# A change to a kernel

A Trainium2 kernel in raw Bass. Each change is traced through the code before it is run; then its result is given, and at the end why.

## The inputs

From the reference program:

~~~python
D_MODEL = 1024
BATCH = 1
SEQ = 256
DEPTH = 2
GRID_W = 64
CTX_LEN = 256
NORM_EPS = 1e-6
ROPE_BASE = 10000.0
DEEPNORM_ALPHA = (2.0 * DEPTH) ** 0.25
DEEPNORM_BETA = (8.0 * DEPTH) ** -0.25
MLA_HEADS = 8
MLA_Q_LORA = 256
MLA_KV_LORA = 128
MLA_NOPE = 64
MLA_ROPE = 32
MLA_V = 64
MLA_SCALE = (MLA_NOPE + MLA_ROPE) ** -0.5
DN_HEADS = 8
DN_HEAD_DIM = 64
DN_WIDTH = DN_HEADS * DN_HEAD_DIM
DN_CONV = 5
DN_CHUNK = 64
GQA_HEADS = 8
GQA_KV_HEADS = 2
GQA_GROUP = GQA_HEADS // GQA_KV_HEADS
GQA_HEAD_DIM = 64
GQA_SCALE = GQA_HEAD_DIM ** -0.5
WINDOW = 128
Q_BLOCK = 128
N_EXPERTS = 64
TOP_K = 8
N_GROUPS = 8
TOPK_GROUPS = 4
EXPERT_DIM = 256
SHARED_DIM = 256
ROUTED_SCALE = 2.5
EXPERT_BLOCK = 128
IN_SIZES = (MLA_Q_LORA, MLA_KV_LORA, MLA_ROPE,
            3 * DN_WIDTH, 2 * DN_HEADS, 2 * DN_HEADS, DN_WIDTH,
            GQA_HEADS * GQA_HEAD_DIM, GQA_KV_HEADS * GQA_HEAD_DIM, GQA_KV_HEADS * GQA_HEAD_DIM,
            3 * D_MODEL)
D_IN = sum(IN_SIZES)
~~~

The reference program's inputs, by name, type and shape:

~~~text
x: float32 [1, 256, 1024]
c: float32 [1, 1024]
ctx: float32 [1, 256, 1024]
c_ctx: float32 [1024]
w_ada: float32 [2, 1024, 6144]
b_ada: float32 [2, 6144]
w_in: float32 [2, 1024, 6336]
mla_q_norm: float32 [2, 256]
mla_kv_norm: float32 [2, 128]
w_uq: float32 [2, 256, 768]
w_ukv: float32 [2, 128, 1024]
dn_conv: float32 [2, 5, 1536]
dn_a_log: float32 [2, 2, 8]
dn_dt_bias: float32 [2, 2, 8]
dn_norm: float32 [2, 64]
gqa_sink: float32 [2, 8]
w_o_mla: float32 [2, 512, 1024]
w_o_dn: float32 [2, 512, 1024]
w_o_gqa: float32 [2, 512, 1024]
w_out: float32 [2, 1024, 1024]
ln1_g: float32 [2, 1024]
ln1_b: float32 [2, 1024]
w_router: float32 [2, 1024, 64]
router_bias: float32 [2, 64]
w_exp_gate: float32 [2, 64, 1024, 256]
w_exp_up: float32 [2, 64, 1024, 256]
w_exp_down: float32 [2, 64, 256, 1024]
w_sh_gate: float32 [2, 1024, 256]
w_sh_up: float32 [2, 1024, 256]
w_sh_down: float32 [2, 256, 1024]
ln2_g: float32 [2, 1024]
ln2_b: float32 [2, 1024]
~~~

## The kernel

This version passes the check below. Parts that the changes do not touch are left out, as marked.

~~~python
from contextlib import ExitStack
import numpy as np
import concourse.bass as bass
from concourse import mybir
F32 = mybir.dt.float32
I32 = mybir.dt.int32
ALU = mybir.AluOpType
ACT = mybir.ActivationFunctionType
AX = mybir.AxisListType
P = 128
D = 1024
KT = D // P
DEPTH = 2
SEG = 256
T = 2 * SEG
# ... lines 16 to 20 left out
H = 8
# ... lines 22 to 28 left out
CH = 64
# ... lines 30 to 34 left out
SLOTS = 4
# ... lines 36 to 48 left out
ZCH = [(0, 0, 416), (1952, 416, 512), (2464, 928, 512), (2976, 1440, 288)]
# ... lines 50 to 54 left out
def constants():
# ... lines 56 to 108 left out
    at, cols = {}, 0
    for n, v in parts.items():
        at[n] = (cols, v.shape[1])
# ... lines 112 to 126 left out
def trunk(nc, a, out, depth=DEPTH):
    with ExitStack() as ctx:
        def sb(name, shape, dt=F32):
            return ctx.enter_context(nc.sbuf_tensor(name, shape, dt))
        shared = [ctx.enter_context(nc.semaphore(f"s_stage{i}")) for i in range(100)]
# ... lines 132 to 136 left out
        def own_sem(name):
            return ctx.enter_context(nc.semaphore(name))
        X = sb("X", [P, NT, D])
        UT = sb("UT", [P, KT, T])
# ... lines 141 to 152 left out
        PS = ctx.enter_context(nc.psum_tensor("PS", [P, 8, 512], F32))
# ... lines 154 to 181 left out
        s_wfree = own_sem("s_wfree")
# ... lines 183 to 195 left out
        for l in range(depth):
# ... lines 197 to 205 left out
            for b, nm in enumerate(("w_o_mla", "w_o_dn", "w_o_gqa")):
                for c in range(2):
                    g0 = C_GATES + b * D + c * 512
                    use(("gate", l, b, c), [(0, *by_k(a["w_in"][l, :, g0:g0 + 512], 512))])
# ... lines 210 to 217 left out
        count = [0, 0, 0]
        for n, moves in enumerate(plan):
            count[n % 3] += 16 * len(moves)
            ready.append(count[n % 3])
        def slot(key, off=0, *dims):
            base = RING[:, where[key] % 3, off:off + int(np.prod(dims))]
            return base.rearrange("p (k n) -> p k n", k=dims[0])
        def landed(pe, key):
            n = where[key]
            pe.wait_ge(s_slot[n % 3], ready[n])
        s_shared = [own_sem(f"s_shared{i}") for i in range(4)]
        ROUTER = AR[:, 0:KT * T].rearrange("p (k n) -> p k n", k=KT)[:, :, 0:NE]
        SHARED_GATE = UT[:, :, 0:FE]
        SHARED_UP = X[:, 0:2, :].rearrange("p t (a n) -> p (t a) n", n=FE)
# ... lines 232 to 245 left out
        def ada_product(e, chunk, b, off):
            w = slot(("ada", *chunk), 0, KT, 512)
# ... lines 248 to 274 left out
        def modulation(e, l, which, dst, s, segs):
            n = 0
            for i, w in enumerate(which):
                for g in segs:
                    e.dma_start(dst[:, g, i, :], mod_d[l, g:g + 1, w * D:(w + 1) * D].broadcast_to([P, D])).then_inc(s, 16)
                    n += 16
# ... lines 281 to 303 stand in the diff
                sem(f"s_u0_{x}") for x in ("c", "ct", "cs", "b", "ps", "ev", "rt", "mt", "tp", "te", "ted"))
            s_id, s_x = sem("s_u0_id"), [sem(f"s_u0_x{t}") for t in range(NT)]
            first_loads.update(ident=s_id, x=s_x)
            cr = SM[0:2 * KT, 64:64 + P]
            row = ar(16896, len(ADA_FIRST), P)
            def act(e, ch):
# ... lines 310 to 315 left out
                for t in range(NT):
                    e.wait_ge(s_tp, 2 * t + 1)
                    for k in range(4):
                        scale, shift = modulated(t, k)
                        m = e.activation(UT[:, k, t * P:(t + 1) * P], PS[:, 2 * t % 4, k * P:(k + 1) * P], ACT.Identity, bias=shift, scale=scale)
                    m.then_inc(s_te, 1)
            def pe(e):
                def turned(t):
                    e.wait_ge(s_x[t], 16)
                    for g in range(2):
# ... lines 326 to 328 left out
                        for k in range(4):
                            m = e.transpose(PS[:, n % 4, k * P:(k + 1) * P], X[:, t, (4 * g + k) * P:(4 * g + k + 1) * P], ident)
# ... lines 331 to 335 left out
                for i, chunk in enumerate(ADA_FIRST):
# ... lines 337 to 339 left out
                    landed(e, ("ada", *chunk))
# ... lines 341 to 344 left out
                    e.sem_inc(s_wfree, 1)
# ... lines 346 to 351 left out
            def dve(e, ch):
# ... lines 353 to 359 left out
                for t in range(NT):
                    e.wait_ge(s_tp, 2 * t + 2)
                    for k in range(4, 8):
                        scale, shift = modulated(t, k)
                        m = e.tensor_scalar(UT[:, k, t * P:(t + 1) * P], PS[:, (2 * t + 1) % 4, (k - 4) * P:(k - 3) * P], scale, shift, ALU.mult, ALU.add)
# ... lines 365 to 386 left out
        def stage_z(l, t0):
# ... lines 388 to 422 left out
            def act(e, ch):
                e.dma_start(gain[:, 0:256], a["mla_q_norm"][l:l + 1, :].broadcast_to([P, 256])).then_inc(s_g, 16)
                e.dma_start(gain[:, 256:384], a["mla_kv_norm"][l:l + 1, :].broadcast_to([P, 128])).then_inc(s_g, 16)
                def heads_out(i):
                    kind, t = jobs[i]
                    for g in range(2):
                        e.wait_ge(s_hp, 2 * i + g + 1)
                        dst = qT if kind == "q" else kTm
                        e.activation(dst[0:QK, 4 * g:4 * g + 4, t * P:(t + 1) * P],
                                     PS[0:QK, 4 + g, :].rearrange("p (h q) -> p h q", h=4), ACT.Copy, scale=MLA_SCALE if kind == "q" else 1.0).then_inc(s_he, 1)
                def products_out(i):
# ... lines 434 to 437 left out
                    for g in range(2):
                        e.wait_ge(s_pj, 2 * i + g + 1)
                        b = PS[:, 2 + g, :]
                        if kind == "q":
                            e.activation(o[:, 4 * g:4 * g + 4, :], b[:, 0:384].rearrange("p (h n) -> p h n", h=4), ACT.Copy).then_inc(s_pe_, 1)
                        else:
                            kv = b.rearrange("p (h n) -> p h n", h=4)
                            e.activation(o[:, 4 * g:4 * g + 4, 0:NOPE], kv[:, :, 0:NOPE], ACT.Copy)
                            e.activation(V[:, t, 256 * g:256 * (g + 1)].rearrange("p (h n) -> p h n", h=4), kv[:, :, NOPE:], ACT.Copy).then_inc(s_pe_, 1)
                for what, i in order:
                    if what == "z" and i % 2 == 0:
                        c, t, dst, n = items[i]
                        e.wait_ge(s_ps, i + 1)
                        e.activation(ZA[:, t, dst:dst + n], bank_of(i), ACT.Copy).then_inc(s_ea, 1)
# ... lines 452 to 454 left out
                    if what == "turn":
                        for t in range(NT):
                            e.wait_ge(s_tp, t + 1)
                            lo = 0 if t >= t0 else 2
                            e.activation(cT[:, lo:3, t * P:(t + 1) * P],
                                         PS[:, t % 2, lo * P:384].rearrange("p (k q) -> p k q", q=P), ACT.Copy).then_inc(s_te, 1)
# ... lines 461 to 509 left out
            def pe(e):
                def product(i):
# ... lines 512 to 523 left out
                    if i + 1 == len(items) or items[i + 1][0] != c:
                        e.wait_ge(s_ps, i + 1)
                        e.sem_inc(s_wfree, 1)
# ... lines 527 to 573 left out
                e.sem_inc(s_wfree, 1)
# ... lines 575 to 589 left out
        def stage_gqa(l, t0):
            s_sk, s_tp, s_te = (sem(f"s_gq_{x}") for x in ("sk", "tp", "te"))
            groups = [("k", t) for t in range(NT)] + [("q", t) for t in range(t0, NT)]
            def act(e, ch):
                e.dma_start(sm(0, H), a["gqa_sink"][l:l + 1, :].broadcast_to([P, H])).then_inc(s_sk, 16)
                for i, (kind, t) in enumerate(groups):
                    e.wait_ge(s_tp, i + 1)
                    if kind == "k":
                        e.activation(kT2[:, :, t * P:(t + 1) * P], PS[:, i % 4, 0:256].rearrange("p (g q) -> p g q", g=2), ACT.Copy).then_inc(s_te, 1)
                    else:
                        e.activation(qT[:, 0:4, t * P:(t + 1) * P], PS[:, i % 4, :].rearrange("p (g q) -> p g q", g=4), ACT.Copy, scale=GQA_SCALE).then_inc(s_te, 1)
# ... lines 601 to 610 left out
        def stage_attend(l, gqa, t0):
# ... lines 612 to 623 left out
            at = {}
            if l == 0:
                at = {s: 10 * int(gqa) + i for i, s in enumerate((2, 4, 6, 8, 9, 10, 12, 13, 14, 15))}
# ... lines 627 to 632 left out
            def pe(e):
# ... lines 634 to 676 left out
                for s in range(n + late + 1):
                    if s - 1 in at:
                        e.wait_ge(s_ap, at[s - 1] + 1)
                        e.sem_inc(s_wfree, 1)
                    if s in at:
                        chunk = ADA_LATER[at[s]]
                        landed(e, ("ada", *chunk))
                        if at[s]:
                            e.wait_ge(s_ae, at[s])
                        ada_product(e, chunk, 7, at[s] % 4 * P).then_inc(s_ap, 1)
# ... lines 687 to 697 left out
            def act(e, ch):
                for s in range(n + late + 1):
# ... lines 700 to 711 left out
                    if 0 <= p < n:
                        nk = keys(p) // P
                        for j in range(2):
# ... lines 715 to 718 left out
                            e.activation(PT[:, i % 4, 0:nk, :], PS[:, 4 + j, 0:nk * P].rearrange("p (k q) -> p k q", k=nk), ACT.Copy).then_inc(s_pt, 1)
                    p = s - late - 1
                    if p >= 0:
                        t, hp = steps[p]
                        e.wait_ge(s_pv, 2 * p + 2)
                        e.activation(dst[:, hp, t * P:(t + 1) * P], PS[:, 6, 0:P], ACT.Copy).then_inc(s_o, 1)
# ... lines 725 to 801 left out
        def stage_dn_prep(l, t0):
# ... lines 803 to 824 left out
            def act(e, ch):
# ... lines 826 to 865 left out
                for m in range(12 + 2):
                    if m >= 2:
                        i = m - 2
                        e.wait_ge(s_tp, i + 1)
                        e.activation(DT[:, tiles_of(i), i * P:(i + 1) * P], PS[:, 2 + i % 2, :].rearrange("p (t c) -> p t c", t=NT)[:, tiles_of(i)], ACT.Copy).then_inc(s_te, 1)
# ... lines 871 to 884 left out
                    if m == 12:
                        for i, (t, which) in enumerate(turns):
                            e.wait_ge(s_qp, i + 1)
                            dst = (qTd, kTd)[which]
                            e.activation(dst[:, :, t * P:(t + 1) * P], PS[:, 4 + i % 2, :].rearrange("p (j q) -> p j q", j=4), ACT.Copy).then_inc(s_qe, 1)
# ... lines 890 to 893 left out
                    if m < 12:
# ... lines 895 to 899 left out
                        e.activation(XC[:, m % 2, segs(m), 2:2 + SEG], PS[:, m % 2, :].rearrange("p (s n) -> p s n", s=2)[:, segs(m)], ACT.Copy).then_inc(s_xc, 1)
            def dve(e, ch):
# ... lines 902 to 933 left out
                def sums(t):
                    e.wait_ge(s_sq, t + 1)
                    e.tensor_reduce(ss[:, t, keyed(t)], sq[:, t % 2, :].rearrange("p (h n) -> p h n", n=HD)[:, keyed(t)], AX.X, ALU.add).then_inc(s_ss, 1)
# ... lines 937 to 975 left out
            def pe(e):
# ... lines 977 to 996 left out
                for m in range(12 + 1):
                    if m < 12:
                        key = ("dqkv", l, m // 4)
# ... lines 1000 to 1007 left out
                        if m % 4 == 3:
                            e.wait_ge(s_zp, m + 1)
                            e.sem_inc(s_wfree, 1)
# ... lines 1011 to 1036 left out
            def pool(e, ch):
# ... lines 1038 to 1046 left out
                for to, of in ((begs, beg), (egcs, egc)):
                    for d in range(2):
                        ch.run(e.tensor_copy(to[half(0), :, d], of[half(0), d]))
                        ch.run(e.tensor_copy(to[half(1), :, d], of[half(1), 1 - d]))
# ... lines 1051 to 1055 left out
                first = cst("nlvl0").rearrange("p (o n) -> p o n", o=1).broadcast_to([P, 2 * H, CH // 2])
                e.tensor_tensor(even(W0), even(A0), first, ALU.mult)
# ... lines 1058 to 1062 left out
        O_DN = ar(B0 + 6144, 4, T)
# ... lines 1064 to 1066 left out
        def stage_dn_scan(l, t0):
            nm = f"s_ds_"
            (s_m, s_gc, s_df, s_e, s_fa, s_fm, s_dt, s_kk, s_kq, s_qk, s_a, s_n, s_n0, s_jm, s_vk, s_vb, s_kg, s_tk, s_tq,
             s_ws, s_t, s_wt, s_vn, s_kv, s_o1, s_o2, s_S, s_od, s_S2) = (sem(nm + x) for x in (
                 "m", "gc", "df", "e", "fa", "fm", "dt", "kk", "kq", "qk", "a", "n", "n0", "jm", "vk", "vb", "kg", "tk", "tq",
                 "ws", "t", "wt", "vn", "kv", "o1", "o2", "S", "od", "S2"))
            s_r, s_tr, s_tc, s_x, s_xm, s_y = ([sem(f"{nm}{x}{g}") for g in range(2)] for x in ("r", "tr", "tc", "x", "xm", "y"))
# ... lines 1074 to 1094 left out
            begs, egcs = scan_start(l)[3:]
            XY, RT, VQ = (0, 2), 4, 6
            n = NT
# ... lines 1098 to 1104 stand in the diff
            def flat(v):
                return v.rearrange("p u j n -> p (u j) n")
            def every(v):
                return v.rearrange("p q u j n -> p (q u j) n")
            def bank(b):
# ... lines 1110 to 1114 left out
            def first(v, s):
# ... lines 1116 to 1137 left out
            def pe(e):
                rev, blk = cst("rev"), cst("blk")
                quads = [(u, c, c if u == 0 else 1 - c) for u in range(2) for c in range(2)]
                def decays(s):
# ... lines 1142 to 1144 left out
                    elif s:
# ... lines 1146 to 1149 left out
                def products(s, other):
                    for j in range(4):
                        for p in range(2):
                            for u, c, b in quads:
                                at = u * 256 + j * CH
                                m = e.matmul(PS[half(c), RT + p, at:at + CH], tokens(kTd, s, u, c, p, j), tokens(other, s, u, c, p, j), start=True, stop=True)
# ... lines 1156 to 1170 left out
                def turned(s):
                    if s + 1 < n:
                        e.wait_ge(s_df, 2 * (s + 1) + 2)
                    elif s - 1 in outs:
# ... lines 1175 to 1181 left out
                def level_x(s, v, g):
                    e.wait_ge(s_r[g], 6 * s + v)
# ... lines 1184 to 1196 left out
                def k_s(s, k):
# ... lines 1198 to 1204 left out
                    for T_, at in ((kTd, 0), (qTd, 256)):
                        if T_ is kTd or s in outs:
                            for j in range(4):
                                for u in range(2):
                                    c = k if u == 0 else 1 - k
                                    for p in range(2):
                                        m = e.matmul(PS[half(c), VQ + p, at + j * HD:at + (j + 1) * HD], tokens(T_, s, u, c, p, j), S[half(p), u, j, :], start=True, stop=True)
                    m.then_inc(s_ws, 1)
                def w_t(s, k):
                    e.wait_ge(s_t, 2 * s + k + 1)
                    if k == 0:
                        for g in range(2):
                            e.wait_ge(s_r[g], 6 * (s + 1))
# ... lines 1218 to 1223 left out
                def k_v(s, k):
# ... lines 1225 to 1233 left out
                def q_v(s, k, turn):
# ... lines 1235 to 1240 left out
                    elif k == 0:
# ... lines 1242 to 1244 left out
                            c = k if u == 0 else 1 - k
                            p = (c + turn) % 2
                            m = e.matmul(PS[half(c), VQ + p, 256 + j * HD:256 + (j + 1) * HD], QKD[s % 2][half(c), p, u, j, :], VN[half(c), p, j, :], start=True, stop=True)
# ... lines 1248 to 1267 stand in the diff
                            w_t(s - 1, v // 4)
                        if s and v in (2, 5):
                            k_v(s - 1, v // 5)
                            q_v(s - 1, v // 5, 0)
                        if s and v == 3:
                            k_s(s - 1, 1)
                        if s + 1 < n and v == 2:
                            decays(s + 1)
                        if v == 3:
# ... lines 1277 to 1287 stand in the diff
                    if k == 0:
                        keys_by_queries(n - 1)
                    gates("w_t", k)
                    w_t(n - 1, k)
                    gates("k_v", k)
                    k_v(n - 1, k)
# ... lines 1294 to 1301 stand in the diff
                    of = T_[:, :, BACK[s] * P:(BACK[s] + 1) * P].rearrange("p j (c n) -> p j c n", c=2)
                    return e.activation(to, of[:, :, :, ::-1], ACT.Copy)
                def turned_keys(s):
# ... lines 1305 to 1316 left out
                def other_half(s, v):
                    for g in range(2):
# ... lines 1319 to 1325 left out
                        for c in range(2):
                            m = e.activation(TC[g][half(1 - c)], W[half(c), g, 1], ACT.Copy)
                        m.then_inc(s_tc[g], 1)
                def v_new(s, k):
                    e.wait_ge(s_wt, 2 * s + k + 1)
                    e.activation(VN, steps(0), ACT.Copy).then_inc(s_vn, 1)
                e.sem_inc(s_e, 2)
                turned_keys(0)
                for s in range(n):
# ... lines 1335 to 1346 left out
                    e.activation(VK.rearrange("p t h n -> p t (h n)"), PS[:, RT:RT + 2, :], ACT.Copy).then_inc(s_vk, 1)
                    if s + 1 < n:
                        turned_keys(s + 1)
                    other_half(s, 4)
                    if s:
                        v_new(s - 1, 1)
# ... lines 1353 to 1362 stand in the diff
                    for u in range(2):
                        e.tensor_tensor(DD[:, :, u], PS[:, RT + u, :].rearrange("p (q j n) -> p q j n", q=2, j=4), per_parity(gc[:, u, s]), ALU.subtract).then_inc(s_df, 1)
                def gram_tiles(s):
                    e.wait_ge(s_kk, s + 1)
                    e.wait_ge(s_fm, s + 1)
                    for g in range(2):
                        a = flat(A[s % 2][:, g])
                        e.tensor_tensor(a, bank(RT + g), a, ALU.mult).then_inc(s_a, 1)
                    for g in range(2):
                        w = firsts(flat(W0[:, g]), 0)
                        e.tensor_tensor(w, firsts(bank(RT + g), 0), w, ALU.mult).then_inc(s_n, 1)
                    e.wait_ge(s_n, 2 * (s + 1))
                    w = firsts(every(W0), 0)
                    e.tensor_tensor(w, w, over_heads(first(cst("eye"), 0).rearrange("p a b -> p (a b)"), 2 * H), ALU.add).then_inc(s_n0, 1)
                def first_inverse(s):
# ... lines 1378 to 1380 left out
                    for g in range(2):
                        e.transpose(R[s % 2][:, g].rearrange("p u j n -> p (u j n)"), W0[:, g].rearrange("p u j n -> p (u j n)")).then_inc(s_r[g], 1)
# ... lines 1383 to 1385 left out
                def level_r(s, v, g):
                    e.wait_ge(s_y[g], 5 * s + v)
                    r = seconds(flat(R[s % 2][:, g]), v)
                    e.tensor_tensor(r, r, all_cols(of_set(XY[g], 32), v), ALU.subtract).then_inc(s_r[g], 1)
                def level_tr(s, v, g):
                    e.wait_ge(s_r[g], 6 * s + v + 1)
# ... lines 1392 to 1402 left out
                def by_queries(s):
                    if s in outs:
                        e.wait_ge(s_kq, s - outs[0] + 1)
                        e.wait_ge(s_dt, s - outs[0] + 1)
                        for g in range(2):
                            d = flat(QKD[s % 2][:, g])
                            e.tensor_tensor(d, bank(RT + g), d, ALU.mult).then_inc(s_qk, 1)
# ... lines 1410 to 1430 left out
                for s in range(n):
                    if s:
                        values_left(s - 1, 0)
                    for v in range(1, LEVELS):
# ... lines 1435 to 1438 left out
                        if s + 1 < n and v == top:
# ... lines 1440 to 1448 left out
                        if v < top:
                            level_tr(s, v, 0)
                            level_tr(s, v, 1)
                        if s + 1 < n and v == top:
# ... lines 1453 to 1462 stand in the diff
                def decay_columns(s):
                    for u in range(2):
                        m = e.tensor_tensor(DD[:, :, u], per_parity(g2[:, u, s]), cst("tri").rearrange("p (a b n) -> p a b n", a=1, b=1).broadcast_to([P, 2, 4, CH]), ALU.mult)
# ... lines 1466 to 1522 left out
        def ln_stats(e, ch, t, i, s_var):
            st, mv = sm(0, 2, 6), sm(16 + 4 * i, 2)
            for c in range(2):
                ch.add(e.bn_stats(st[:, c, :], X[:, t, c * 512:(c + 1) * 512]))
# ... lines 1527 to 1532 left out
        def ln_apply(e, ch, t, i, lnb, s_std):
# ... lines 1534 to 1536 left out
            ch.add(e.scalar_tensor_tensor(out=X[:, t, :], in0=X[:, t, :], scalar=mv[:, 0:1], in1=lnb[:, 0], op0=ALU.subtract, op1=ALU.mult))
            ch.sync()
            ch.run(e.scalar_tensor_tensor(out=X[:, t, :], in0=X[:, t, :], scalar=rs, in1=lnb[:, 1], op0=ALU.mult, op1=ALU.add))
        def stage_merge(l, t0):
            nm = f"s_mg_"
            s_gp, s_sg, s_op, s_tm, s_mt, s_ld, s_yp, s_ye, s_var, s_std, s_nx, s_next, s_t1, s_u, s_tp, s_te, s_up = (
                sem(nm + x) for x in ("gp", "sg", "op", "tm", "mt", "ld", "yp", "ye", "var", "std", "nx", "next", "t1", "u", "tp", "te", "up"))
# ... lines 1544 to 1551 left out
            MT = ar(0, KT, T)
            TM = ar(4096, 2, T)
            SGb = ar(B0, KT, T)
            GM = ar(B0 + 4096 + 4096, 2, 1, D)
            LNB = ar(B0 + 4096 + 6144, 2, D)
            ty = ar(B0, 2, 512)
            up = ar(B0 + 4096 + 8192, 2, D)
            mb, u, tmp = ar(ZW * NT, 2, 2, D), ar(4096, 2, D), ar(ZW * NT + 4096, 2, D)
            n0 = t0 * P
# ... lines 1561 to 1571 stand in the diff
                for t in tiles:
                    for which in range(2):
                        for c in range(2):
                            mat, o = (cst("ident"), o_tile(t, c)) if which == 0 else (cst("rev"), o_tile(BACK[t], 1 - c))
                            m = e.matmul(PS[half(c), 4 + t, :], mat[half(c), half(c)], o[half(c)], start=which == 0, stop=which == 1)
                    m.then_inc(s_sum, 1)
# ... lines 1578 to 1593 stand in the diff
                            e.sem_inc(s_wfree, 1)
                    if b == 0:
                        for i, t in enumerate(tiles):
                            e.wait_ge(s_o, i + 1)
# ... lines 1598 to 1602 left out
                    key = ("o", l, b)
                    landed(e, key)
                    w = slot(key, 0, 4, D)
                    for mt in range(KT):
                        i = b * KT + mt
                        if i >= 2:
                            e.wait_ge(s_tm, i - 1)
                        else:
                            e.wait_ge(s_sg, KT - 1 + i)
                        for k in range(4):
                            m = e.matmul(PS[:, 2 + i % 2, n0:T], w[:, k, mt * P:(mt + 1) * P], src[b][:, k, n0:T], start=k == 0, stop=k == 3)
                        m.then_inc(s_op, 1)
                    e.wait_ge(s_op, KT * (b + 1))
                    e.sem_inc(s_wfree, 1)
                e.wait_ge(s_tm, 3 * KT)
                e.wait_ge(s_mt, 2 * KT)
                w = [slot(("out", l, c), 0, KT, 512) for c in range(2)]
                for ti in range(nt + 1):
                    if ti < nt:
                        t = tiles[ti]
                        for c in range(2):
                            i = 2 * ti + c
                            if ti == 0:
                                landed(e, ("out", l, c))
# ... lines 1627 to 1631 left out
                    if ti == nt:
                        e.wait_ge(s_yp, 2 * nt)
                        e.sem_inc(s_wfree, 1)
                        e.sem_inc(s_wfree, 1)
# ... lines 1636 to 1648 left out
            def act(e, ch):
# ... lines 1650 to 1662 left out
                for i in range(made):
                    e.activation(gate_of(i), gate_of(i), ACT.Sigmoid).then_inc(s_sg, 1)
                for i in range(made, 3 * KT):
# ... lines 1666 to 1679 stand in the diff
                        for j, t in enumerate(tiles):
                            e.wait_ge(s_turned, j + 1)
                            e.activation(O_DN[:, :, t * P:(t + 1) * P], PS[:, 4 + t, :].rearrange("p (j q) -> p j q", j=4), ACT.Copy).then_inc(s_dn, 1)
# ... lines 1683 to 1686 left out
                for i, t in enumerate(tiles):
                    root(e, i, s_var, s_std)
                    for g in range(2):
                        e.wait_ge(s_tp, 2 * i + g + 1)
                        e.activation(UT[:, 4 * g:4 * g + 4, t * P:(t + 1) * P],
                                     PS[:, (2 * i + g) % 4, :].rearrange("p (k q) -> p k q", k=4), ACT.Copy).then_inc(s_te, 1)
# ... lines 1693 to 1707 left out
            def dve(e, ch):
# ... lines 1709 to 1722 left out
                for i, t in enumerate(tiles):
                    e.wait_ge(s_sq, i + 1)
                    ch.add(e.tensor_reduce(ss[:, t], by_head(sq[:, t]), AX.X, ALU.add))
# ... lines 1726 to 1734 left out
                for i in range(3 * KT):
                    mt = i % KT
                    e.wait_ge(s_op, i + 1)
                    e.wait_ge(s_sg, i + 1)
# ... lines 1739 to 1742 left out
                    o = MT[:, mt, n0:T] if i < KT else TM[:, i % 2, n0:T]
                    e.tensor_tensor(o, gate_of(i), PS[:, 2 + i % 2, n0:T], ALU.mult).then_inc(s_tm, 1)
                if l == 0:
                    e.wait_ge(s_xl, 16)
# ... lines 1747 to 1753 left out
                for ti, t in enumerate(tiles):
# ... lines 1755 to 1779 left out
                    e.scalar_tensor_tensor(out=X[:, t, :], in0=X[:, t, :], scalar=rs, in1=LNB[:, 1], op0=ALU.mult, op1=ALU.add).then_inc(s_ln, 1)
            def pool(e, ch):
                for i in range(KT, 3 * KT):
# ... lines 1783 to 1785 left out
                    mt = i % KT
                    e.tensor_tensor(MT[:, mt, n0:T], MT[:, mt, n0:T], TM[:, i % 2, n0:T], ALU.add).then_inc(s_mt, 1)
# ... lines 1788 to 1801 left out
        def stage_route(l, t0):
            nm = f"s_ro_"
            s_b, s_lg, s_lc, s_lt, s_sc, s_m, s_ct, s_bi, s_be, s_gp, s_sg, s_h, s_hp, s_he, s_yp, s_ye, s_wk, s_placed = (
# ... lines 1805 to 1835 left out
            def act(e, ch):
                e.wait_ge(s_lt, 1)
                e.activation(SC[:, t0:NT].rearrange("p (h c) n -> p h c n", h=2), PS[:, 0, 256:256 + nh].rearrange("p (c h n) -> p h c n", h=2, n=NE), ACT.Sigmoid).then_inc(s_sc, 1)
                def gated(i):
# ... lines 1840 to 1843 left out
                    e.activation(UPs[:, i % 2], PS[:, 4 + i % 2, FE:2 * FE], ACT.Copy).then_inc(s_sg, 1)
                gated(0)
                for i in range(nt):
# ... lines 1847 to 1849 left out
                    e.activation(HTs[:, i % 2], PS[:, 2, 0:256].rearrange("p (k q) -> p k q", k=2), ACT.Copy).then_inc(s_he, 1)
                    for c in range(2):
                        e.wait_ge(s_yp, 2 * i + c + 1)
                        e.activation(FS[:, t0 + i, c * 512:(c + 1) * 512], PS[:, 3 - 2 * c, :], ACT.Copy).then_inc(s_ye, 1)
# ... lines 1854 to 1866 left out
            def pool(e, ch):
                for i in range(nt):
                    e.wait_ge(s_sg, i + 1)
# ... lines 1870 to 1875 left out
            def gate_up(e, i, halves):
                t = t0 + i
                if i >= 2:
                    e.wait_ge(s_sg, i - 1)
# ... lines 1880 to 1892 left out
            def pe(e):
# ... lines 1894 to 1966 left out
                if not last:
                    e.sem_inc(s_wfree, 2)
# ... lines 1969 to 2169 left out
        def stage_experts(l, t0):
# ... lines 2171 to 2205 left out
            def gather(e, b):
                q, col, h = b % 2, b % nb, parts_of(b)
                e.indirect_dma_start(out=XG[:, q, 0:width_of(b)], out_offset=None, in_=u_d.rearrange("t (h n) -> (t h) n", h=h),
                                     in_offset=bass.IndirectOffsetOnAxis(ap=IXG[:, col:col + 1], axis=0),
                                     bounds_check=h * T - 1, oob_is_err=False).then_inc(s("xg", q), 16)
            def scatter(e, b):
                q, h = b % 2, parts_of(b)
                e.indirect_dma_start(out=y_d.rearrange("t (h n) -> (t h) n", h=h), out_offset=bass.IndirectOffsetOnAxis(ap=IXS[:, q:q + 1], axis=0),
                                     in_=YB[:, q, 0:width_of(b)], in_offset=None,
                                     bounds_check=h * TOPK * T - 1, oob_is_err=False).then_inc(s("sc", q), 16)
# ... lines 2216 to 2300 left out
            def act(e, ch):
                def turned_rows(b):
                    q, per = b % 2, width_of(b) // P
                    e.activation(XT[:, q, 0:per], PS[:, q, 0:width_of(b)].rearrange("p (k n) -> p k n", k=per), ACT.Copy).then_inc(s("xt", q), 1)
# ... lines 2305 to 2307 left out
                with e.Fori(0, pairs(e)) as i:
                    for b in range(nb):
# ... lines 2310 to 2319 left out
                        e.activation(HT[:, q, 0:2 * slots_of(b)], PS[:, 4, 0:2 * slots_of(b)], ACT.Copy).then_inc(s("hte", q), 1)
# ... lines 2321 to 2329 left out
            def one_hot(e, b, dest, base, x, own):
# ... lines 2331 to 2339 left out
                e.tensor_reduce(ROWS[:, q, 0:n], OH[:, t0:NT, 0:n].rearrange("p t n -> p n t"), AX.X, ALU.add).then_inc(s("oh", q), 1)
# ... lines 2341 to 2343 left out
            def indices(e, b, own):
# ... lines 2345 to 2350 left out
                e.tensor_scalar(IXG[:, col:col + 1], IXV[:, col:col + 1], h * FAR | (h * T - 1), None, ALU.bitwise_and).then_inc(s("ixd", q), 1)
# ... lines 2352 to 2413 left out
        def load_first_experts(sp, l, send_list, done):
            if l < DEPTH - 1:
                send_list()
            else:
                sp.wait_ge(s_wfree, done)
# ... lines 2419 to 2426 left out
        def load_experts(sp, l, done):
# ... lines 2428 to 2431 left out
            if l < DEPTH - 1:
                sp.wait_ge(s_wfree, done)
# ... lines 2434 to 2436 left out
            def entry(j, i):
                b, more = last_block[j - SLOTS], (nb // 2 if j >= SLOTS else 0)
                load_expert(sp, l, j % SLOTS, listed(sp, i * entries + j),
                            lambda: sp.wait_ge(m_["gu"][b % 2], i * (nb // 2) + (more + b // 2 + 2)),
                            lambda: sp.wait_ge(m_["y"][b % 2], i * (nb // 2) + (more + b // 2 + 1)))
# ... lines 2442 to 2447 left out
        def stage_combine(l, t0):
            more = l < depth - 1
# ... lines 2450 to 2469 left out
            def ahead(e):
# ... lines 2471 to 2492 left out
            def act(e, ch):
                if nt > 2:
                    diagonals(e, 2)
                for i, t in enumerate(tiles):
# ... lines 2497 to 2506 left out
                    else:
                        e.wait_ge(s_x, i + 1)
                        e.dma_start(out[0, (t - 2) * P:(t - 1) * P, :], X[:, t, :]).then_inc(s_out, 16)
                if not more:
                    e.wait_ge(s_out, 16 * nt)
            def pe(e):
                def transposes(i):
                    e.wait_ge(s_x, i + 1)
                    for g in range(2):
# ... lines 2516 to 2518 left out
                        for k in range(4):
                            m = e.transpose(PS[:, n % 4, k * P:(k + 1) * P], X[:, tiles[i], (4 * g + k) * P:(4 * g + k + 1) * P], ident)
                        m.then_inc(s_tp, 1)
                def first_products():
                    landed(e, ("z", l + 1, 0))
                    n = ZCH[0][2]
                    w = slot(("z", l + 1, 0), 0, KT, n)
                    e.wait_ge(s_ad, nt - 1)
                    for t in range(NT - 1):
                        o = early_of(t)
                        e.wait_ge(s_te, 2 * t + 2)
                        for k in range(KT):
                            m = e.matmul(o, UT[:, k, t * P:(t + 1) * P], w[:, k, n - o.shape[-1]:n], start=k == 0, stop=k == KT - 1)
                for i in range(nt):
# ... lines 2533 to 2541 left out
                    if more and i:
                        transposes(i - 1)
                if more:
                    first_products()
                    transposes(nt - 1)
            def dve(e, ch):
                def first(i):
# ... lines 2549 to 2555 left out
                def rest(i):
# ... lines 2557 to 2565 left out
                    ch.run(e.scalar_tensor_tensor(out=X[:, t, :], in0=X[:, t, :], scalar=ALPHA, in1=FS[:, t, :], op0=ALU.mult, op1=ALU.add))
                    ln_stats(e, ch, t, i, s_var)
                first(0)
                e.wait_ge(s_ld, n_ld)
                first(1)
                for i, t in enumerate(tiles):
# ... lines 2572 to 2574 left out
                    if i + 2 < nt:
                        first(i + 2)
                if more:
                    e.wait_ge(s_tp, 2 * nt)
                    t = tiles[nt - 1]
                    for k in range(4, 8):
                        scale, shift = modulated(t, k)
                        m = e.tensor_scalar(UT[:, k, t * P:(t + 1) * P], PS[:, (2 * nt - 1) % 4, (k - 4) * P:(k - 3) * P], scale, shift, ALU.mult, ALU.add)
                    m.then_inc(s_ted, 1)
            return dict(act=act, dve=dve, pe=pe, sp=sp)
        def phase(*made):
            taken.clear()
            phases.append([(name, f(*args)) for name, f, *args in made])
        for l in range(depth):
            t0 = 0 if l < DEPTH - 1 else 2
            phase(*([("u0", stage_start)] if l == 0 else []), (f"z{l}", stage_z, l, t0), (f"matt{l}", stage_attend, l, False, t0),
                  (f"gqa{l}", stage_gqa, l, t0), (f"gatt{l}", stage_attend, l, True, t0))
            phase((f"dnp{l}", stage_dn_prep, l, t0), (f"dns{l}", stage_dn_scan, l, t0))
# ... lines 2593 to 2599 stand in the diff
        def barrier(e, who):
            met[who] = met.get(who, 0) + 1
            e.drain().then_inc(s_bar, 1)
            e.wait_ge(s_bar, 5 * met[who])
        def send(sp, upto):
            nonlocal sent
            for n in range(sent, upto):
                if n >= 3:
                    sp.wait_ge(s_wfree, n - 2)
# ... lines 2609 to 2619 left out
        def run_sync(sp, n):
            nonlocal ended
            if n == 0:
                sp.dma_start(CB[:, 0:P], a["const"][:, 0:P]).then_inc(first_loads["ident"], 16)
                send(sp, 3)
                for i in range(4):
                    sp.dma_start(X[:, i, :], (a["ctx"][0], a["x"][0])[i // 2][(i % 2) * P:(i % 2 + 1) * P, :]).then_inc(first_loads["x"][i], 16)
            for name, st in phases[n]:
                if name in stage_of_experts:
                    load_experts(sp, stage_of_experts[name], last_of[stage_of_experts[name]])
                else:
                    if "sp" in st:
                        st["sp"](sp)
                    ended += uses.get(name, uses.get(name[:-1], 0))
# ... lines 2634 to 2636 left out
                    elif "sp_after" in st:
                        st["sp_after"](sp)
                if name == "u0":
# ... lines 2640 to 2661 left out
_INS = ["x", "c", "ctx", "c_ctx", "w_ada", "b_ada", "w_in", "mla_q_norm", "mla_kv_norm", "w_uq", "w_ukv",
# ... lines 2663 to 2682 left out
~~~

## The check

Each version is built for the chip and then run in the instruction-level simulator with its race detector on. The run must end, and the outputs must be finite and agree with the reference within bounds. A version can fail by a data race, a semaphore race, a deadlock, NaN or inf, wrong values, a read of memory that it has not written, or a refusal by the build. The simulator fills memory that was never written with NaN and refuses most reads of bytes that still belong to an earlier tile. The race detector takes semaphore waits and drains, with what follows from them, as order. Queue order serves between TensorE's matmuls and transposes, except in the row-tile case below; on another engine it does not order a compute instruction's write after an earlier compute instruction's read, whatever the distance. It also counts as data races, when nothing orders them, two engines on one PSUM bank and 32-partition quadrant, reads included; two matmuls from different row tiles of one tiling mode into one bank and quadrant; and two Pool instructions in which different Q7 cores both read or both write the same 16 partitions, the cores being counted from each operand's start partition. A wait on an engine's compute instruction covers its earlier compute instructions. Most reads of SBUF or PSUM bytes last written under another tensor's name are refused, padding included.

## Change 1, to the kernel above

~~~diff
--- before.py
+++ after.py
@@ -281,23 +281,37 @@
             return n
         B0 = ZW * NT + 3 * 2048
         KEPT = X.rearrange("p t (a n) -> p (t a) n", n=2 * P)
-        KEPT_UNITS = 3
+        KEPT_UNITS = (8, 6)
         s_gate_made = [own_sem(f"s_gate_made{l}") for l in range(depth)]
         s_gate_kept = [own_sem(f"s_gate_kept{l}") for l in range(depth)]
-        KEPT_BANK = (6, 3, 2)
+        KEPT_BANK = ((6, 7, 3, 3, 2, 3, 0, 1), (6, 3, 3, 3, 0, 1))
+        KEPT_BESIDE = ((2, 3, 4, 5), (1, 2, 3))
+        KEPT_AHEAD = ({3: 3, 5: 4}, {2: 2, 3: 3})
+        def kept_bank(l, u):
+            bank = PS[:, KEPT_BANK[l][u], :]
+            if u in KEPT_BESIDE[l]:
+                return bank.rearrange("p (j n) -> p j n", n=P)[:, :, P // 2:]
+            return bank[:, 0:2 * P].rearrange("p (j n) -> p j n", n=P // 2)
         def gate_steps(e, l, first, count):
             for i in range(first, first + count):
                 u, k = i // KT, i % KT
                 mt, n0 = (u // 2, u % 2 * 2 * P) if l == 0 else (u, 2 * P)
+                key = ("gate", l, 0, mt // 4)
                 if k == 0:
-                    landed(e, ("gate", l, 0, 0))
-                w = slot(("gate", l, 0, 0), 0, KT, 512)
-                m = e.matmul(PS[:, KEPT_BANK[u], 0:2 * P], w[:, k, mt * P:(mt + 1) * P], UT[:, k, n0:n0 + 2 * P], start=k == 0, stop=k == KT - 1)
+                    landed(e, key)
+                    if u in KEPT_AHEAD[l]:
+                        e.wait_ge(s_gate_kept[l], KEPT_AHEAD[l][u])
+                w = slot(key, 0, KT, 512)
+                m = e.matmul(kept_bank(l, u), w[:, k, mt % 4 * P:(mt % 4 + 1) * P], UT[:, k, n0:n0 + 2 * P].rearrange("p (j n) -> p j n", n=P // 2), start=k == 0, stop=k == KT - 1)
                 if k == KT - 1:
                     m.then_inc(s_gate_made[l], 1)
         def keep_gates(e, l, u):
             e.wait_ge(s_gate_made[l], u + 1)
-            e.activation(KEPT[:, u], PS[:, KEPT_BANK[u], 0:2 * P], ACT.Copy).then_inc(s_gate_kept[l], 1)
+            to = KEPT[:, u].rearrange("p (j n) -> p j n", n=P // 2)
+            if u in KEPT_BESIDE[l]:
+                e.tensor_copy(to, kept_bank(l, u)).then_inc(s_gate_kept[l], 1)
+            else:
+                e.activation(to, kept_bank(l, u), ACT.Copy).then_inc(s_gate_kept[l], 1)
         first_loads = {}
         def stage_start():
             s_c, s_ct, s_cs, s_b, s_ps, s_ev, s_rt, s_mt, s_tp, s_te, s_ted = (
@@ -1098,7 +1112,7 @@
             outs = [s for s in range(n) if s >= t0]
             tile_of = [list(range(NT)), list(BACK)]
             top = LEVELS - 1
-            GATES_AT = {("first", 0): 7, ("first", 1): 1, ("k_s", 0): 3, ("w_t", 0): 1, ("k_v", 0): 2, ("q_v", 0): 2,
+            GATES_AT = {("first", 0): 7, ("k_s", 0): 3, ("w_t", 0): 1, ("k_v", 0): 2, ("q_v", 0): 2,
                         ("k_s", 1): 2, ("w_t", 1): 3, ("k_v", 1): 1, ("q_v", 1): 2}
             def of_set(b0, off):
                 return PS[:, b0:b0 + 2, :].rearrange("p b (j m) -> p (b j) m", m=P)[:, :, off:off + 32]
@@ -1248,20 +1262,25 @@
                     m.then_inc(s_o2, 1)
                 at = [0]
                 def gates(name, k):
-                    gate_steps(e, l, at[0], GATES_AT[name, k])
-                    at[0] += GATES_AT[name, k]
+                    more_gates(GATES_AT[name, k])
+                def more_gates(count):
+                    gate_steps(e, l, at[0], count)
+                    at[0] += count
+                def gates_of_level(s, v):
+                    if s == 0:
+                        return ((2 if v == 1 else 1, 1) if v < top else (0, 0)) if l == 0 else (int(v == 3), 0)
+                    return (0, 0) if v == top else (2, 2) if s == n - 1 and l == 0 else (1, 1)
                 e.sem_inc(s_gc, 1)
                 keys_by_keys(0)
                 gates("first", 0)
                 for s in range(n):
                     if s == 1:
-                        e.wait_ge(s_gate_kept[l], 1)
+                        e.wait_ge(s_gate_kept[l], 2 - l)
                     if s:
                         k_s(s - 1, 0)
                         keys_by_queries(s - 1)
                     for v in range(1, LEVELS):
-                        if s == 0 and v == 3:
-                            gates("first", 1)
+                        ahead, behind = gates_of_level(s, v)
                         level_x(s, v, 0)
                         level_x(s, v, 1)
                         if s and v in (1, 4):
@@ -1277,11 +1296,14 @@
                             turned(s)
                         if s + 1 < n and v == 4:
                             keys_by_keys(s + 1)
+                        more_gates(ahead)
                         level_y(s, v, 0)
                         level_y(s, v, 1)
                         if s and v in (2, 5):
                             q_v(s - 1, v // 5, 1)
-                e.wait_ge(s_r[1], 6 * n)
+                        more_gates(behind)
+                for g in range(2):
+                    e.wait_ge(s_r[g], 6 * n)
                 for k in range(2):
                     gates("k_s", k)
                     k_s(n - 1, k)
@@ -1294,8 +1316,9 @@
                     q_v(n - 1, k, 0)
                     gates("q_v", k)
                     q_v(n - 1, k, 1)
-                assert at[0] == KEPT_UNITS * KT
-                e.sem_inc(s_wfree, 1)
+                assert at[0] == KEPT_UNITS[l] * KT
+                e.wait_ge(s_gate_made[l], KEPT_UNITS[l])
+                e.sem_inc(s_wfree, 2)
             def act(e, ch):
                 def turn(to, T_, s):
                     to = to.rearrange("p (j c n) -> p j c n", j=4, c=2)
@@ -1353,10 +1376,12 @@
                     else:
                         keep_gates(e, l, 0)
                     other_half(s, 5)
+                    if s == 0 and l == 0:
+                        keep_gates(e, l, 1)
                     turned_queries(s)
                 for k in range(2):
                     v_new(n - 1, k)
-                    keep_gates(e, l, 1 + k)
+                    keep_gates(e, l, KEPT_UNITS[l] - 2 + k)
             def dve(e, ch):
                 def differences(s):
                     e.wait_ge(s_gc, s + 1)
@@ -1453,10 +1478,14 @@
                             first_inverse(s + 1)
                         if s and v in (2, 5):
                             output(s - 1, v // 5)
+                    if 0 < s < n - 1:
+                        keep_gates(e, l, s + 1 - l)
                 for k in range(2):
                     values_left(n - 1, k)
                     if k == 0:
                         by_queries(n - 1)
+                        for u in KEPT_BESIDE[l][2:]:
+                            keep_gates(e, l, u)
                     state(n - 1, k)
                     output(n - 1, k)
             def pool(e, ch):
@@ -1561,11 +1590,11 @@
             tiles = range(t0, NT)
             nt = len(tiles)
             src = (O_MLA, O_DN, O_GQA)
-            made, more = divmod(KEPT_UNITS, nt // 2)
+            made = KEPT_UNITS[l] // (nt // 2)
             s_xl = sem(nm + "xl")
-            KEPTr = X[:, 0, 0:(made + 1) * nt * P].rearrange("p (m n) -> p m n", m=made + 1) if more else KEPT[:, 0:made]
+            KEPTr = X[:, 0:2].rearrange("p t (m n) -> p (t m) n", n=nt * P)
             def gate_of(i):
-                return KEPTr[:, i] if i < made + more else SGb[:, i % KT, n0:T]
+                return KEPTr[:, i] if i < made else SGb[:, i % KT, n0:T]
             def gate_bank(i):
                 return i % 4 if i < KT else i % 2
             def pe(e):
@@ -1578,16 +1607,15 @@
                 for b in range(3):
                     for mt in range(0 if b else made, KT):
                         i = b * KT + mt
-                        n1 = n0 + 2 * P * more if i == made else n0
                         key = ("gate", l, b, mt // 4)
                         landed(e, key)
                         w = slot(key, 0, KT, 512)
                         if i >= KT:
                             e.wait_ge(s_sg, i - 1)
-                        elif i >= 4:
+                        elif i >= made + 4:
                             e.wait_ge(s_sg, i - 3)
                         for k in range(KT):
-                            m = e.matmul(PS[:, gate_bank(i), n1:T], w[:, k, (mt % 4) * P:(mt % 4 + 1) * P], UT[:, k, n1:T], start=k == 0, stop=k == KT - 1)
+                            m = e.matmul(PS[:, gate_bank(i), n0:T], w[:, k, (mt % 4) * P:(mt % 4 + 1) * P], UT[:, k, n0:T], start=k == 0, stop=k == KT - 1)
                         m.then_inc(s_gp, 1)
                         if mt % 4 == 3:
                             e.wait_ge(s_gp, i + 1 - made)
@@ -1666,14 +1694,10 @@
                     e.wait_ge(s_gp, i + 1 - made)
                     if i >= KT:
                         e.wait_ge(s_tm, i - KT + 1)
-                    if i == made and more:
-                        e.activation(gate_of(i)[:, 0:2 * P], gate_of(i)[:, 0:2 * P], ACT.Sigmoid)
-                        e.activation(gate_of(i)[:, 2 * P:], PS[:, gate_bank(i), 2 * P:T], ACT.Sigmoid).then_inc(s_sg, 1)
-                    else:
-                        e.activation(gate_of(i), PS[:, gate_bank(i), n0:T], ACT.Sigmoid).then_inc(s_sg, 1)
-                    if i == KT + KEPT_UNITS:
+                    e.activation(gate_of(i), PS[:, gate_bank(i), n0:T], ACT.Sigmoid).then_inc(s_sg, 1)
+                    if i == KT + made:
                         if l == 0:
-                            e.dma_start(X[:, 0, :], a["ctx"][0][0:P, :]).then_inc(s_xl, 16)
+                            e.dma_start(X[:, 0:2, :], a["ctx"][0].rearrange("(t p) d -> p t d", p=P)).then_inc(s_xl, 16)
                         else:
                             load_shared_up(e, l)
                     if i == KT - 1:
@@ -2593,7 +2617,7 @@
             phase((f"mrg{l}", stage_merge, l, t0), (f"rt{l}", stage_route, l, t0), (f"ex{l}", stage_experts, l, t0), (f"cb{l}", stage_combine, l, t0))
         stage_of_experts = {f"ex{l}": l for l in range(depth)}
         last_of = {l: n for n, l in moe_after.items()}
-        uses = {"u0": 4, "matt0": 10, "gatt0": 10, "z": len(ZCH) + 1, "dnp": 3, "dns": 1, "mrg": 11, "rt0": 2}
+        uses = {"u0": 4, "matt0": 10, "gatt0": 10, "z": len(ZCH) + 1, "dnp": 3, "dns": 2, "mrg": 10, "rt0": 2}
         JOINED = ('u', 'mrg', 'rt', 'ex')
         sent = ended = 0
         met = {}
~~~

### Trace

1. The hunks, in order.
   - Helpers: `KEPT_UNITS` becomes (8, 6), with banks `((6,7,3,3,2,3,0,1),(6,3,3,3,0,1))`. Units in `KEPT_BESIDE` use columns 64:128 of each 128-column block. `KEPT_AHEAD` adds waits on `s_gate_kept`, the key becomes `("gate", l, 0, mt // 4)`, and `keep_gates` uses `tensor_copy` for the beside units.
   - Scan tables: `("first", 1)` is gone.
   - Scan TensorE: `gates_of_level` places steps before and after `level_y`; the s == 1 wait is `2 - l`; both `s_r` are awaited at the tail; `s_wfree` rises by 2 after a wait on `s_gate_made`.
   - Scan ScalarE: it keeps unit 1 when l == 0, and the last two units in the tail.
   - Scan VectorE: it keeps units `s + 1 - l` after the level loop, and the rest in the tail.
   - Merge: `made`, `KEPTr`, the `s_sg` wait, full-width gates, and a two-tile reload of X.
   - `uses`: dns 2, mrg 10.

2. Step totals. The counters `6 * s + v` and `5 * s + v` give v = 1..5 and top = 5; n = NT = 4. For l = 0: first 7. At s = 0, (2,1) then three times (1,1) gives 9. At s = 1 and 2, 8 each; at s = 3, 4 × 4 = 16. The tail adds 8 + 8. The sum is 7+9+16+16+16 = 64 = 8 × 8. For l = 1: 7+1+8+8+8+16 = 48 = 6 × 8. The assert holds.

3. Which unit runs where, for l = 0: unit 0 ends at s=0 v=1, and unit 1 (steps 8..15) ends at s=0 v=4. Unit 2 is s=1, unit 3 is s=2, units 4 and 5 are s=3, and units 6 and 7 are the tail. For l = 1: unit 1 is s=1, unit 2 is s=2, unit 3 is s=3, and units 4 and 5 are the tail.

4. Do the merge shapes meet? l = 0: made = 8 // 2 = 4, and `KEPTr` has n = 512, so m = 2 per tile and 4 gates over X[:, 0:2]. Units 2mt and 2mt+1 of `KEPT` are those same 512 columns. l = 1: made = 6, n = 256, eight entries, and unit u is mt. Both agree. The `[P, 4, 64]` output and the moving view each hold 256 columns, one bank, fp32.

5. Weight slots. Merge now releases 1 + 2 + 2 gate chunks, 3 "o" and 2 "out", 10 in all, against 11 before; the scan releases 2 against 1. The sum stays 12. `e.wait_ge(s_gate_made[l], KEPT_UNITS[l])` precedes the `sem_inc`, so the last read of chunk 0 has completed. What the scan's other release stands for is in left-out plan lines. Chunk 1 for l = 1 is behind `landed`. Nothing fails here on the printed lines.

6. Do beside units share a bank with live data? `XY = (0, 2)`, and `of_set(b0, off)` spans banks b0 and b0+1, columns off:off+32 of every block. For g = 1 this is banks 2 and 3, all partitions. Columns 64:128 are free, so no bytes overlap. The banks are the same though, and the Trainium skill's PSUM page makes the collision unit bank × quadrant, with reads included and disjoint columns no protection.

7. Take l = 0, s = 1, v = 1. TensorE issues `level_x` for both g, w_t and decays as due, then `more_gates(1)`: unit 2, k = 0, bank 3. Then come `level_y(1, 1, 0)` and `level_y(1, 1, 1)`, and `more_gates(behind)`: unit 2, k = 1, again bank 3. `gate_steps` waits only when k == 0: `landed`, and `s_gate_kept` if the unit is in `KEPT_AHEAD`. For k = 1 there is no wait at all.
   On VectorE, `level_r(1, 1, 1)` does `e.wait_ge(s_y[g], 5 * s + v)`, that is s_y[1] >= 6, then reads `all_cols(of_set(XY[g], 32), v)`, banks 2 and 3. It is released by the `level_y` just before the gate matmul.
   Is the gate matmul ordered after that read? Its only predecessors on the queue are `level_y` and the `more_gates` call. The next wait that covers the read is the `level_x` wait on s_r[1] at v = 2, which comes after the gate matmul. So VectorE reads bank 3 while TensorE writes it, with no order either way. This follows largely from printed lines.

8. A middle trip, s = 2, v = 3: unit 3, bank 3, steps k = 4 and 5. k = 5 again stands behind `level_y(2, 3, 1)` with no wait. At s = 3 for l = 0, two steps stand behind each level, unit 4 in bank 2 and unit 5 in bank 3. For l = 1, units 1 to 3 in bank 3 repeat the pattern. The "ahead" step also falls between X and its reader, whose lines are left out.

9. Does the keeping copy add a second conflict? At s = 1, VectorE runs `first_inverse(2)` inside the level loop, taking s_r[1] to 13, and only afterwards runs `keep_gates(e, l, 2)`, a `tensor_copy` out of bank 3. TensorE's `level_x(2, 1, 1)` prints a wait for s_r[1] >= 13 and uses set XY[1]. `KEPT_AHEAD[0][3] = 3` is waited on only in the `more_gates` after that `level_x`. The printed waits leave the copy and this write unordered, though part of `level_x` is left out.

10. Written-bits. Unit 2 stays open across s = 1 while `level_y` puts new products in bank 3. The PSUM page says that a first matmul clears the bits of the whole bank on its quadrants. The gate's next `start=False` matmul would then overwrite its partial sum. The `start` flags of `level_x` and `level_y` are left out. `level_y` puts fresh products at the same columns at every level, likely with a clearing start, so wrong gate sums on a chip are likely as well.

11. Remaining places. Unit 1 in bank 7 at s = 0: the VQ work begins at s = 1 with `k_s(0, 0)`, behind the wait for 2 kept. Tail units 6 and 7 use banks 0 and 1 after both s_r reach 24, when the last `level_r` reads are done. The VectorE copies of units 4 and 5 read banks 2 and 3, which the tail's printed gates do not write. Reload of X[:, 0:2] at i = 12: TensorE's and ScalarE's use of kept gates is past, and `s_tm` >= 5 has covered the products of gates 0..3. These close.

12. Weighing: the gate step behind `level_y(…, 1)` against `level_r`'s read of bank 3 is unordered on every schedule and recurs at every beside step, so the race detector should report it during the run. The forecast is a data race by PSUM bank conflict, first in the layer 0 scan at s = 1.

Verdict before the run: it fails with a data race (chance of passing: 6 in 100).

### Result

The version failed with a data race.

~~~text
PsumBankConflict: PSUM bank conflict (core 0): PE WRITE(PS) and the earlier DVE READ(PS) both use PSUM bank 3, partitions 0-31, and nothing orders them: the earlier instruction is DVE instruction #443 and engine PE is only synchronized with DVE instructions through #441.
Prior Instruction I-6975 : DVE TensorTensor wait:S[s_stage65]>=6 out=[dt.float32@BIG_set+6400:[[40192, 128], [1, 256]]] in=[dt.float32@PS_set+1024:[[4096, 128], [128, 8], [1, 32]], dt.float32@CB_set+928:[[2925, 128], [0, 8], [1, 32]]] op=AluOpType.mult  update:S[s_stage67]++1
Current Instruction I-4754 :  PE Matmult wait:S[s_slot0]>=192 out=[dt.float32@PS_set+1600:[[4096, 128], [128, 4], [1, 64]]] in=[dt.float32@UT_set:[[4096, 128], [1, 256]], dt.float32@BIG_set+28032:[[40192, 128], [1, 128]]] start_tensor_calc=True stop_tensor_calc=False tile_size=(128, 128) tile_position=(0, 0) 
~~~

## Trying a fix

The message names the ahead step, which step 8 only touched on; step 7 took the behind step. PE writes offset 1600 = 3 × 512 + 64: bank 3, unit 2, k = 0, s = 1, v = 1. DVE's masked read at offset 1024 covers banks 2 and 3; its wait for 6 = 5 × 1 + 1 and its update fit `s_x[1]` and `s_xm[1]`. `more_gates(ahead)` precedes any wait for that read. Behind steps race `level_r`; step 9's copy races the next `level_x`. Step 10's cleared bits also likely break sums spread over levels. A repair must run each unit unbroken where set 1 is quiet, behind `s_xm[1]` and before `level_y(s, v, 1)`, a wait that product likely has already, and hold each later trip for the kept copy.

~~~diff
--- before.py
+++ after.py
@@ -1270,11 +1270,11 @@
                     if s == 0:
                         return ((2 if v == 1 else 1, 1) if v < top else (0, 0)) if l == 0 else (int(v == 3), 0)
-                    return (0, 0) if v == top else (2, 2) if s == n - 1 and l == 0 else (1, 1)
+                    return (KT if v == 2 or (v == 4 and s == n - 1 and l == 0) else 0, 0)
                 e.sem_inc(s_gc, 1)
                 keys_by_keys(0)
                 gates("first", 0)
                 for s in range(n):
-                    if s == 1:
-                        e.wait_ge(s_gate_kept[l], 2 - l)
+                    if s:
+                        e.wait_ge(s_gate_kept[l], s + 1 - l)
                     if s:
                         k_s(s - 1, 0)
@@ -1297,6 +1297,7 @@
                         if s + 1 < n and v == 4:
                             keys_by_keys(s + 1)
+                        level_y(s, v, 0)
+                        e.wait_ge(s_xm[1], 5 * s + v)
                         more_gates(ahead)
-                        level_y(s, v, 0)
                         level_y(s, v, 1)
                         if s and v in (2, 5):
~~~

At the new place both readers of banks 2 and 3 are done or not yet released, and eight unbroken steps keep the written-bits. Totals stay 64 and 48; the kept counts 2, 3, 4 and 1, 2, 3 match copies that precede the next trip's work. The risk lies in left-out lines: `s_xm[1]` must rise once per level, and the X tiles and weight releases must suit the longer keeping. A pass is somewhat more likely than not. Chance of passing: 72 in 100.

The patched version passed the check.

The pass agrees with the cause, but leaves steps 9 and 10 untested alone; the patched version was not run on a chip. The patch cures the fault and keeps 8 and 6 units, giving up their spread over the levels after s = 0. The try's "must" is too strong: steps behind a wait for `s_r[1]` >= 6 * s + v and before `level_x(s, v, 1)` would also find set 1 quiet. The `s_xm[1]` count was a guess at left-out lines. That wait also runs where no gate needs it, and the `KEPT_AHEAD` waits repeat the one at the trip's top.

## Why change 1 failed

The deciding rule is in the message and on the Trainium skill's PSUM page: two engines must not use one bank and 32-partition quadrant unordered, even at disjoint columns. Before the change, the gate units in banks 3 and 2 ran only in the tail, behind `e.wait_ge(s_r[1], 6 * n)`. The results on a chip could be wrong where the two accesses overlap in time: the same page measures collisions as `PSUM_COLLISION` with mostly wrong reads.

The trace in hindsight. Step 6 decided it with the shared bank, and step 7 with gate steps that have no wait on VectorE.

Step 12 is false in expecting the report for "the gate step behind `level_y(…, 1)`" against `level_r`, and in saying that this pair recurs "at every beside step": the steps ahead of `level_y` meet the masked read instead. The reported write is the k = 0 step ahead of `level_y`, and the read takes columns 0:32 rather than 32:64. Step 8 named that gap only in passing, since the reader's lines are left out. The `level_r` pair follows from printed waits as a later instance, which the failing run did not reach.

Step 9 (the copy of unit 2 against `level_x`) and step 10 (cleared bits) were not reached either. Step 10 rests on left-out `start` flags and stays likely. The patched version meets both: it waits for the kept copy at the top of each trip after the first, and from s = 1 on runs each unit's eight steps inside the levels without a break. Steps 5 and 11 also lean partly on left-out lines.

To carry over. When matmuls are interleaved into a loop using spare columns of a PSUM bank, list every other engine's read or write of that bank and quadrant and check that each added matmul, from its first step on, is ordered after that access or before it. Disjoint columns do not separate two engines in one bank and quadrant. Check too that no clearing start in that bank and quadrant falls between the steps of one sum.
